# A change to a kernel

A Trainium2 kernel in Tile. Each change is traced through the code before it is run; then its result is given, and at the end why.

## The inputs

From the reference program:

~~~python
D_MODEL = 2048
BATCH = 1
SEQ = 256
DEPTH = 1
HEAD_DIM = 128
N_KV_HEADS = 4
DILATED_PATTERNS = ((128, 1), (512, 4), (2048, 16))
N_PATTERNS = len(DILATED_PATTERNS)
N_Q_HEADS = N_KV_HEADS * N_PATTERNS
Q_WIDTH = N_Q_HEADS * HEAD_DIM
KV_WIDTH = N_KV_HEADS * HEAD_DIM
ATTN_OUT_WIDTH = N_KV_HEADS * HEAD_DIM
ROT_DIMS = HEAD_DIM // 4
ROPE_THETA = 500000.0
LRU_WIDTH = D_MODEL - ATTN_OUT_WIDTH
LRU_BLOCK_WIDTH = 128
LRU_BLOCKS = LRU_WIDTH // LRU_BLOCK_WIDTH
CONV_WIDTH = 4
LRU_C = 8.0
IN_PROJ_WIDTH = Q_WIDTH + 2 * KV_WIDTH + 2 * LRU_WIDTH
D_FF = 256 * ((8 * D_MODEL // 3 + 255) // 256)
D_PLE = 256
LN_EPS = 1e-5
DEEPNORM_ALPHA = (2.0 * DEPTH) ** 0.25
DEEPNORM_BETA = (8.0 * DEPTH) ** -0.25
kernel_name = 'hybrid_rglru_dilated_attn_macaron_deepnorm'
~~~

The reference program's inputs, by name, type and shape:

~~~text
x: float32 [1, 256, 2048]
p: float32 [1, 1, 256, 256]
positions: int32 [1, 256]
ffn1_w_gate: float32 [1, 2048, 5632]
ffn1_w_up: float32 [1, 2048, 5632]
ffn1_w_down: float32 [1, 5632, 2048]
ln1_g: float32 [1, 2048]
ln1_b: float32 [1, 2048]
w_in: float32 [1, 2048, 5632]
conv_w: float32 [1, 4, 1536]
conv_b: float32 [1, 1536]
w_rgate: float32 [1, 12, 128, 128]
b_rgate: float32 [1, 1536]
w_igate: float32 [1, 12, 128, 128]
b_igate: float32 [1, 1536]
lru_lambda: float32 [1, 1536]
w_out: float32 [1, 2048, 2048]
ln2_g: float32 [1, 2048]
ln2_b: float32 [1, 2048]
ffn2_w_gate: float32 [1, 2048, 5632]
ffn2_w_up: float32 [1, 2048, 5632]
ffn2_w_down: float32 [1, 5632, 2048]
ln3_g: float32 [1, 2048]
ln3_b: float32 [1, 2048]
w_ple_proj: float32 [1, 256, 2048]
w_ple_gate: float32 [1, 2048, 2048]
~~~

## The kernel

This version passes the check below.

~~~python
import concourse.bass as bass
import concourse.tile as tile
from concourse import mybir
from concourse.masks import make_identity
F32 = mybir.dt.float32
F32R = mybir.dt.float32r
I32 = mybir.dt.int32
AF = mybir.ActivationFunctionType
ALU = mybir.AluOpType
AX = mybir.AxisListType
P = 128
D = 2048
S = 256
KB = D // P
FF = 5632
NCH = FF // 512
QW, KVW, LRU = 1536, 512, 1536
C_X = QW + 2 * KVW
C_Y = C_X + LRU
HOOKS = (4, 5, 6, 7)
D_PLE = 256
HD = 128
ALPHA = 2.0 ** 0.25
EPS = 1e-5
SCALE = HD ** -0.5
GELU_C = 2.0 * 0.7978845608028654
NEG = -1e30
TWO_PI_PARTS = (6.25, 0.03125, 1.9350051879882812e-3, 3.0199159819567529e-7)
MAGIC = 12582912.0
AHEAD = 7
SLOTS = 9
LINE = 16
PI_IN = 3.1415925
class Block:
    def __init__(self, tc, ins, out):
        self.tc, self.nc, self.i, self.out = tc, tc.nc, ins, out
        self.n = 0
    def tile(self, pool, shape, dt, tag):
        self.n += 1
        return pool.tile(shape, dt, tag=tag, name=f"{tag}_{self.n}")
    def wide(self, shape=(P, 4, 256), dt=F32):
        return self.tile(self.work, list(shape), dt, "w4")
    def wide_r(self, shape=(P, 4, 256)):
        return self.tile(self.work, list(shape), F32R, "w4")
    def narrow(self):
        return self.tile(self.work1, [P, 256], F32, "w1")
    def bank(self):
        return self.tile(self.psum, [P, 512], F32, "mm")
    def split(self, hi, lo, src, pool=False):
        self.nc.scalar.copy(hi, src)
        (self.nc.gpsimd if pool else self.nc.vector).tensor_tensor(lo, src, hi.bitcast(F32), op=ALU.subtract)
    def load(self, q):
        e = self.plan[q]
        if e.get("load"):
            e["load"]()
        e["raw"] = self.tile(self.wraw, [P, 2, 512], F32, "raw")
        for k in e["parts"]:
            self.nc.sync.dma_start(e["raw"][:, k, :], e["src"][:, k, :])
    def prepare_hi(self, q):
        while self.loaded < min(len(self.plan), q + 4):
            self.load(self.loaded)
            self.loaded += 1
        e = self.plan[q]
        if e.get("split"):
            e["split"]()
        if e["work"]:
            e["hi"], e["lo"] = self.wide_r((P, 2, 512)), self.wide_r((P, 2, 512))
        else:
            o = LINE if e["stationary"] else 0
            e["hi"] = self.tile(self.whi, [P, 1024 + 4 * LINE], F32R, "hi")[:, o:o + 1024].rearrange("p (k c) -> p k c", k=2)
            e["lo"] = self.tile(self.wlo, [P, 2, 512], F32R, "lo")
            self.live += 1
        for k in e["parts"]:
            self.nc.scalar.copy(e["hi"][:, k, :], e["raw"][:, k, :])
    def prepare_lo(self, q):
        e = self.plan[q]
        eng = self.nc.gpsimd if e["pool"] else self.nc.vector
        for k in e["parts"]:
            eng.tensor_tensor(e["lo"][:, k, :], e["raw"][:, k, :], e["hi"][:, k, :].bitcast(F32), op=ALU.subtract)
    def advance(self, need=0):
        end = min(self.limit, self.taken + AHEAD)
        while self.ready < end and (self.plan[self.ready]["work"] or self.live < SLOTS):
            self.prepare_hi(self.ready)
            self.ready += 1
            self.advance_lo(self.ready - 1 if self.taken else self.ready)
        self.advance_lo(min(need, self.ready))
    def advance_lo(self, end):
        while self.ready_lo < end:
            self.prepare_lo(self.ready_lo)
            self.ready_lo += 1
    def take(self):
        self.advance(self.taken + 1)
        e = self.plan[self.taken]
        self.taken += 1
        self.advance()
        return e
    def done(self, e):
        if not e["work"]:
            self.live -= 1
        self.advance()
    def step(self, queue):
        if queue:
            try:
                next(queue[0])
            except StopIteration:
                queue.pop(0)
    def tick_lru(self):
        self.step(self.lru_q)
    def tick(self):
        self.ticks += 1
        if self.ticks % 2:
            self.tick_lru()
        for queue in (self.att_q, self.gate_q, self.res_q):
            self.step(queue)
    def finish(self, queue):
        while queue:
            for _ in queue[0]:
                pass
            queue.pop(0)
    def make_plan(self):
        i = self.i
        plan = self.plan = []
        def add(w, r0, c0, n=1, **kw):
            for j in range(n):
                plan.append({"src": self.rows2(w, r0 + 256 * j, c0), "work": False, "pool": False,
                             "parts": [slice(0, 2)], "stationary": False, **kw})
        def ffn(name):
            g, u, d = (i[f"{name}_w_{v}"] for v in ("gate", "up", "down"))
            for c in range(NCH):
                add(g, 0, c * 512, 8, stationary=True)
                add(u, 0, c * 512, 8, stationary=True)
                if c:
                    down(d, (c - 1) * 512)
            down(d, (NCH - 1) * 512)
        def down(w, r0):
            for n in range(4):
                add(w, r0, n * 512, 2)
        w, wo = i["w_in"], i["w_out"]
        ffn("ffn1")
        for j in range(8):
            plan[j]["load"] = lambda j=j: self.load_x(j)
            plan[j]["split"] = lambda j=j: self.split_x(j)
            plan[16 + j]["load"] = lambda j=j: self.load_acc(j)
        plan[0]["parts"] = [slice(0, 1), slice(1, 2)]
        v0 = len(plan)
        add(w, 0, QW + KVW, 8)
        for g in range(3):
            add(w, 0, C_X + g * 512, 8, stationary=True)
        for h in range(4):
            add(w, 0, h * 512, 8)
        for g in range(3):
            add(w, 0, C_Y + g * 512, 8, stationary=True)
            down(wo, g * 512)
        down(wo, 3 * 512)
        f0 = len(plan)
        ffn("ffn2")
        p0 = len(plan)
        for n in range(4):
            add(i["w_ple_proj"], 0, n * 512)
        for n in range(4):
            add(i["w_ple_gate"], 0, n * 512, 8)
        for q in (v0, f0, p0):
            for e in plan[q:q + 3]:
                e["work"] = e["pool"] = True
        plan[p0]["load"], plan[p0]["split"] = self.load_p, self.split_p
        self.xraw = {}
        self.limit = len(plan)
        self.loaded = self.ready = self.ready_lo = self.taken = self.live = 0
        self.ticks = 0
        self.lru_q, self.att_q, self.gate_q, self.res_q = [], [], [], []
    def rows2(self, w, r0, c0):
        return w[r0:r0 + 256, c0:c0 + 512].rearrange("(k p) c -> p k c", p=P)
    def mm(self, out, lhsT, rhs, start, stop):
        self.nc.tensor.matmul(out, lhsT=lhsT, rhs=rhs, start=start, stop=stop, skip_group_check=True)
    def mm_stationary_w(self, bank, b, hi, lo, k, kb, tok, start, stop):
        bv = bank.rearrange("p (s t) -> p s t", s=2)
        c = slice(b * P, (b + 1) * P)
        self.mm(bv[:, :, tok], hi[:, k, c], self.xT[:, kb, :, tok], start, False)
        self.mm(bv[:, 0, tok], lo[:, k, c], self.xT[:, kb, 0, tok], False, stop)
    def mm_moving_w(self, bank, act, hi, lo, start, stop):
        ah, al = act
        self.mm(bank, ah, hi, start, False)
        self.mm(bank, ah, lo, False, False)
        self.mm(bank, al, hi, False, stop)
    def x_act(self, kb, t):
        ts = slice(t * P, (t + 1) * P)
        return self.xT[:, kb, 0, ts], self.xT[:, kb, 1, ts]
    def tokens_a(self, e, j, banks, tok, first, on_block=None):
        for b in range(4):
            for k in range(2):
                kb = 2 * j + k
                self.mm_stationary_w(banks[b], b, e["hi"], e["lo"], k, kb, tok, kb == 0 and first, kb == KB - 1)
            if on_block and j == 7:
                on_block(b, banks[b])
    def tokens_b(self, e, j, bank, t, cols=slice(0, 512)):
        for k in range(2):
            kb = 2 * j + k
            self.mm_moving_w(bank[:, cols], self.x_act(kb, t), e["hi"][:, k, cols], e["lo"][:, k, cols], kb == 0, kb == KB - 1)
    def group_a(self, on_block, boundary=False):
        banks = [self.bank() for _ in range(4)]
        if not boundary:
            for j in range(8):
                e = self.take()
                self.tokens_a(e, j, banks, slice(0, 256), True, on_block)
                self.done(e)
                self.tick()
            return
        es = []
        self.limit = self.taken + 8
        for j in range(8):
            es.append(self.take())
            self.tokens_a(es[j], j, banks, slice(0, P), True)
            if j == 1:
                self.advance_lo(self.ready)
            if j in HOOKS:
                self.ln_transpose(1, HOOKS.index(j))
        self.limit = len(self.plan)
        self.res_q.append(self.ln_residual())
        for j in range(8):
            self.tokens_a(es[j], j, banks, slice(P, 256), False, on_block)
            self.done(es[j])
            self.tick()
    def group_b(self, on_bank, boundary=False):
        if not boundary:
            banks = [self.bank() for _ in range(2)]
            for j in range(8):
                e = self.take()
                for t in range(2):
                    self.tokens_b(e, j, banks[t], t)
                self.done(e)
                self.tick()
            for t in range(2):
                on_bank(t, banks[t])
            return
        es = []
        bank = self.bank()
        self.limit = self.taken + 8
        for j in range(8):
            es.append(self.take())
            self.tokens_b(es[j], j, bank, 0)
            if j == 1:
                self.advance_lo(self.ready)
            if j in HOOKS:
                self.ln_transpose(1, HOOKS.index(j))
        self.limit = len(self.plan)
        self.res_q.append(self.ln_residual())
        bank1 = self.bank()
        for j in range(8):
            self.tokens_b(es[j], j, bank1, 1)
            self.done(es[j])
            self.tick()
        on_bank(0, bank)
        on_bank(1, bank1)
    def group_b_last(self, on_part):
        es = []
        bank = self.bank()
        for j in range(8):
            es.append(self.take())
            self.tokens_b(es[j], j, bank, 0)
        on_part(0, bank, slice(0, 512))
        for h in range(2):
            cols = slice(h * 256, h * 256 + 256)
            bank = self.bank()
            for j in range(8):
                self.tokens_b(es[j], j, bank, 1, cols)
            on_part(1, bank, cols)
    def evac_a(self, bank, dst):
        c = self.narrow()
        self.nc.scalar.copy(c, bank[:, 256:])
        self.nc.vector.tensor_tensor(dst, bank[:, :256], c, op=ALU.add)
    def into_acc(self, bank, t, n, first):
        a = self.acc[:, t, n * 512:(n + 1) * 512]
        if first:
            self.nc.vector.scalar_tensor_tensor(a, a, ALPHA, bank, op0=ALU.mult, op1=ALU.add)
        else:
            self.nc.vector.tensor_tensor(a, a, bank, op=ALU.add)
    def down_mm(self, acts, es, t, n, first, mid=None):
        ah, al = acts
        ts = slice(t * P, (t + 1) * P)
        bank = self.bank()
        for k in range(4):
            if k == 2 and mid:
                mid()
            e = es[k // 2]
            self.mm_moving_w(bank, (ah[:, k, ts], al[:, k, ts]), e["hi"][:, k % 2, :], e["lo"][:, k % 2, :], k == 0, k == 3)
        self.into_acc(bank, t, n, first)
    def down(self, acts, first):
        for n in range(4):
            es = [self.take(), self.take()]
            for t in range(2):
                self.down_mm(acts, es, t, n, first)
                self.tick()
            for e in es:
                self.done(e)
    def down_last(self, acts):
        es, st = [], [self.tile(self.small, [P, 4, 6], F32, "bst") for _ in range(2)]
        for n in range(4):
            es.append([self.take(), self.take()])
            self.down_mm(acts, es[n], 0, n, False)
            self.ln_stats(st[0], 0, n)
        self.ln_norm(st[0], 0)
        for n in range(4):
            self.down_mm(acts, es[n], 1, n, False, mid=(lambda: self.ln_transpose(0, 0)) if n == 1 else None)
            self.ln_stats(st[1], 1, n)
            if n < 3:
                for e in es[n]:
                    self.done(e)
            if n > 0:
                self.ln_transpose(0, n)
        self.ln_norm(st[1], 1)
        for e in es[3]:
            self.done(e)
    def ln_stats(self, st, t, n):
        self.nc.vector.bn_stats(st[:, n, :], self.acc[:, t, n * 512:(n + 1) * 512])
    def ln_norm(self, st, t):
        nc = self.nc
        mv = self.tile(self.small, [P, 2], F32, "mv")
        nc.vector.bn_aggr(mv, st)
        ve = self.tile(self.small, [P, 1], F32, "ve")
        nc.vector.tensor_scalar(ve, mv[:, 1:2], EPS, None, op0=ALU.add)
        rs = self.tile(self.small, [P, 1], F32, "rs")
        nc.gpsimd.tensor_tensor(rs, ve, self.mhalf, op=ALU.pow)
        for n in range(4):
            a = self.acc[:, t, n * 512:(n + 1) * 512]
            nc.vector.tensor_scalar(a, a, mv[:, 0:1], rs, op0=ALU.subtract, op1=ALU.mult)
    def ln_transpose(self, t, n):
        nc = self.nc
        ts = slice(t * P, (t + 1) * P)
        p0 = 96 + 32 * self.which
        bank = self.bank()
        z = self.tile(self.qk, [P, 4, P], F32, "qk")
        for q in range(4):
            kb = 4 * n + q
            nc.tensor.transpose(bank[:, q * P:(q + 1) * P], self.acc[:, t, kb * P:(kb + 1) * P], self.ident)
        for q in range(4):
            kb = 4 * n + q
            nc.scalar.activation(z[:, q, :], bank[:, q * P:(q + 1) * P], AF.Identity,
                                 bias=self.par[:, p0 + 16 + kb:p0 + 17 + kb], scale=self.par[:, p0 + kb:p0 + kb + 1])
        self.split(self.xT[:, 4 * n:4 * n + 4, 0, ts], self.xT[:, 4 * n:4 * n + 4, 1, ts], z)
    def ln_residual(self):
        nc, i = self.nc, self.i
        self.which += 1
        names = [f"ln{self.which}_{v}" for v in "gb"]
        for n in range(4):
            gb = self.wide((P, 2, 512))
            for q, v in enumerate(names):
                nc.sync.dma_start(gb[:, q, :], i[v][n * 512:(n + 1) * 512].partition_broadcast(P))
            for t in range(2):
                a = self.acc[:, t, n * 512:(n + 1) * 512]
                nc.gpsimd.tensor_tensor(a, a, gb[:, 0, :], op=ALU.mult)
                nc.gpsimd.tensor_tensor(a, a, gb[:, 1, :], op=ALU.add)
                yield
    def swiglu(self, boundary):
        nc = self.nc
        pend = None
        for c in range(NCH):
            gate = []
            def on_gate(b, bank):
                g = self.narrow()
                self.evac_a(bank, g)
                s = self.narrow()
                nc.scalar.activation(s, g, AF.Sigmoid)
                nc.vector.tensor_tensor(g, g, s, op=ALU.mult)
                gate.append(g)
            self.group_a(on_gate, boundary and c == 0)
            if c == 1 and not boundary:
                self.res_q.append(self.tables())
            ah, al = self.wide_r(), self.wide_r()
            def on_up(b, bank):
                u = self.narrow()
                self.evac_a(bank, u)
                nc.vector.scalar_tensor_tensor(u, gate[b], 0.5, u, op0=ALU.mult, op1=ALU.mult)
                self.split(ah[:, b, :], al[:, b, :], u)
            self.group_a(on_up)
            if pend is not None:
                self.down(pend, c == 1)
            pend = (ah, al)
        self.down_last(pend)
    def setup(self):
        nc, i = self.nc, self.i
        c = self.const
        self.ident = c.tile([P, P], F32, name="ident")
        make_identity(nc, self.ident)
        self.mhalf = c.tile([P, 1], F32, name="mhalf")
        nc.gpsimd.memset(self.mhalf, -0.5)
        self.par = c.tile([P, 192], F32, name="par")
        self.trig = c.tile([P, 2, 2, 16], F32, name="trig")
        self.dec = c.tile([P, 2, 12], F32, name="dec")
    def tables(self):
        nc, i = self.nc, self.i
        nc.sync.dma_start(self.par, i["par"])
        self.mask = self.const.tile([P, 3, 256], F32, name="mask")
        nc.sync.dma_start(self.mask, i["mask"])
        yield
        self.decay_table()
        yield
        self.rope_table()
    def rope_table(self):
        nc, i = self.nc, self.i
        tmp = self.narrow()
        pi = self.tile(self.small, [P, 2], I32, "posi")
        nc.gpsimd.dma_start(pi, i["pos"])
        pf = tmp[:, 96:98]
        nc.vector.tensor_copy(pf, pi)
        inv = tmp[:, 112:128]
        nc.gpsimd.dma_start(inv, i["inv"].partition_broadcast(P))
        ang, k, r = (tmp[:, 32 * q:32 * q + 32].rearrange("p (t f) -> p t f", t=2) for q in range(3))
        for q in range(2):
            nc.vector.tensor_scalar(ang[:, q, :], inv, pf[:, q:q + 1], None, op0=ALU.mult)
        nc.vector.tensor_scalar(k, ang, 0.15915494309189535, MAGIC, op0=ALU.mult, op1=ALU.add)
        nc.vector.tensor_scalar(k, k, MAGIC, None, op0=ALU.subtract)
        for n, part in enumerate(TWO_PI_PARTS):
            nc.vector.scalar_tensor_tensor(r, k, -part, r if n else ang, op0=ALU.mult, op1=ALU.add)
        nc.vector.tensor_scalar(r, r, PI_IN, -PI_IN, op0=ALU.min, op1=ALU.max)
        nc.scalar.activation(self.trig[:, 1], r, AF.Sin)
        nc.vector.tensor_scalar(k, r, -1.0, None, op0=ALU.mult)
        nc.vector.tensor_tensor(k, k, r, op=ALU.max)
        nc.vector.tensor_scalar(k, k, -1.0, 1.5707963267948966, op0=ALU.mult, op1=ALU.add)
        nc.scalar.activation(self.trig[:, 0], k, AF.Sin)
    def decay_table(self):
        nc = self.nc
        tmp = self.narrow()
        lam = self.par[:, 84:96]
        nl, z, s, s2, h = (tmp[:, 12 * q:12 * q + 12] for q in range(5))
        nc.vector.tensor_scalar(nl, lam, -1.0, None, op0=ALU.mult)
        nc.vector.tensor_tensor(z, nl, lam, op=ALU.max)
        nc.scalar.activation(z, z, AF.Exp, scale=-1.0)
        nc.vector.tensor_scalar(s, z, 2.0, None, op0=ALU.add)
        nc.vector.reciprocal(s, s)
        nc.vector.tensor_tensor(s, s, z, op=ALU.mult)
        nc.vector.tensor_tensor(s2, s, s, op=ALU.mult)
        nc.vector.tensor_scalar(h, s2, 1.0 / 17.0, None, op0=ALU.mult)
        for d in (15.0, 13.0, 11.0, 9.0, 7.0, 5.0, 3.0):
            nc.vector.scalar_tensor_tensor(h, h, 1.0 / d, s2, op0=ALU.add, op1=ALU.mult)
        nc.vector.scalar_tensor_tensor(h, h, 1.0, s, op0=ALU.add, op1=ALU.mult)
        nc.vector.tensor_scalar(nl, nl, 0.0, None, op0=ALU.max)
        nc.vector.scalar_tensor_tensor(h, h, 2.0, nl, op0=ALU.mult, op1=ALU.add)
        nc.vector.tensor_scalar(self.dec[:, 0, :], h, -8.0, None, op0=ALU.mult)
        nc.vector.tensor_scalar(self.dec[:, 1, :], h, -4.0, None, op0=ALU.mult)
    def lru(self, g, xb):
        nc, i = self.nc, self.i
        wg = self.wide((P, 2, 4, P))
        wr, wi = wg[:, 0], wg[:, 1]
        nc.gpsimd.dma_start(wr, i["w_rgate"][4 * g:4 * g + 4].rearrange("g i j -> i g j"))
        nc.gpsimd.dma_start(wi, i["w_igate"][4 * g:4 * g + 4].rearrange("g i j -> i g j"))
        xc = self.wide()
        w = lambda b, j: self.par[:, 4 * (4 * g + b) + j:4 * (4 * g + b) + j + 1]
        for bs in ((0, 1), (2, 3)):
            for b in bs:
                nc.vector.tensor_scalar(xc[:, b, :], xb[:, b, :], w(b, 3), self.par[:, 48 + 4 * g + b:49 + 4 * g + b],
                                        op0=ALU.mult, op1=ALU.add)
            for d in (1, 2, 3):
                for b in bs:
                    o = xc[:, b, d:]
                    nc.vector.scalar_tensor_tensor(o, xb[:, b, :256 - d], w(b, 3 - d), o, op0=ALU.mult, op1=ALU.add)
            yield
        yield
        r, ig = self.wide(), self.wide()
        for b in range(4):
            gb = 4 * g + b
            bank = self.bank()
            self.mm(bank[:, :256], wr[:, b, :], xc[:, b, :], True, True)
            self.mm(bank[:, 256:], wi[:, b, :], xc[:, b, :], True, True)
            nc.scalar.activation(r[:, b, :], bank[:, :256], AF.Sigmoid, bias=self.par[:, 60 + gb:61 + gb])
            nc.scalar.activation(ig[:, b, :], bank[:, 256:], AF.Sigmoid, bias=self.par[:, 72 + gb:73 + gb])
            if b % 2:
                yield
        nc.gpsimd.tensor_tensor(ig, ig, xc, op=ALU.mult)
        th = self.wide()
        for b in range(4):
            gb = 4 * g + b
            nc.scalar.activation(th[:, b, :], r[:, b, :], AF.Tanh, scale=self.dec[:, 1, gb:gb + 1])
        yield
        for b in range(4):
            gb = 4 * g + b
            nc.scalar.activation(r[:, b, :], r[:, b, :], AF.Exp, scale=self.dec[:, 0, gb:gb + 1])
        nc.scalar.activation(th, th, AF.Sqrt, scale=-1.0)
        yield
        nc.vector.scalar_tensor_tensor(th, r, 1.0, th, op0=ALU.add, op1=ALU.mult)
        yield
        nc.gpsimd.tensor_tensor(ig, ig, th, op=ALU.mult)
        yield
        hs = self.wide()
        for b in range(4):
            nc.vector.tensor_tensor_scan(hs[:, b, :], r[:, b, :], ig[:, b, :], 0.0, op0=ALU.mult, op1=ALU.add)
        self.hs.append(hs)
    def lru_gate(self, y, hs, rec):
        nc = self.nc
        ah, al = self.wide_r(), self.wide_r()
        rec.extend((ah, al))
        q = self.wide()
        nc.scalar.activation(q, y, AF.Square)
        nc.gpsimd.tensor_tensor(hs, y, hs, op=ALU.mult)
        yield
        nc.vector.tensor_scalar(q, q, 0.044715, 1.0, op0=ALU.mult, op1=ALU.add)
        nc.vector.tensor_tensor(q, q, y, op=ALU.mult)
        yield
        nc.scalar.activation(q, q, AF.Sigmoid, scale=GELU_C)
        yield
        nc.vector.tensor_tensor(q, hs, q, op=ALU.mult)
        yield
        nc.scalar.copy(ah, q)
        yield
        nc.vector.tensor_tensor(al, q, ah.bitcast(F32), op=ALU.subtract)
    def attention(self, h, qks):
        nc = self.nc
        for t in range(2):
            cs = self.trig[:, 0, t:t + 1, :].to_broadcast([P, 4, 16])
            sn = self.trig[:, 1, t:t + 1, :].to_broadcast([P, 4, 16])
            a = self.narrow().rearrange("p (q g f) -> p q g f", q=4, g=4)
            t1, t2 = qks[t][:, :, 0:16], qks[t][:, :, 16:32]
            nc.vector.tensor_tensor(a[:, 0], t1, cs, op=ALU.mult)
            nc.vector.tensor_tensor(a[:, 1], t2, sn, op=ALU.mult)
            nc.vector.tensor_tensor(a[:, 2], t2, cs, op=ALU.mult)
            nc.vector.tensor_tensor(a[:, 3], t1, sn, op=ALU.mult)
            nc.vector.tensor_tensor(t1, a[:, 0], a[:, 1], op=ALU.subtract)
            nc.vector.tensor_tensor(t2, a[:, 2], a[:, 3], op=ALU.add)
        yield
        qT = self.wide()
        for t in range(2):
            bank = self.bank()
            for g in range(4):
                nc.tensor.transpose(bank[:, g * P:(g + 1) * P], qks[t][:, g, :], self.ident)
            nc.scalar.copy(qT[:, :, t * P:(t + 1) * P], bank.rearrange("p (g t) -> p g t", g=4))
        yield
        prs, ps = [self.wide((P, 3, 256)) for _ in range(2)], [self.narrow() for _ in range(2)]
        for t in range(2):
            nk = (t + 1) * P
            for gs in ([0, 1, 2],) if t == 0 else ([0, 1], [2]):
                bank = self.bank()
                for q, g in enumerate(gs):
                    self.mm(bank[:, q * nk:(q + 1) * nk], qT[:, g, t * P:(t + 1) * P], qT[:, 3, :nk], True, True)
                bv = bank[:, :len(gs) * nk].rearrange("p (q k) -> p q k", k=nk)
                gv = slice(gs[0], gs[-1] + 1)
                nc.vector.tensor_tensor(prs[t][:, gv, :nk], bv, self.mask[:, gv, 256 - nk:], op=ALU.add)
        dens, mxs = ([self.tile(self.small, [P, 1], F32, n) for _ in range(2)] for n in ("den", "mx"))
        for t in range(2):
            nc.vector.tensor_reduce(mxs[t], prs[t][:, :, :(t + 1) * P], AX.XY, ALU.max)
            nc.vector.tensor_scalar(mxs[t], mxs[t], -SCALE, None, op0=ALU.mult)
        yield
        for t in range(2):
            pv = prs[t][:, :, :(t + 1) * P]
            nc.scalar.activation(pv, pv, AF.Exp, bias=mxs[t], scale=SCALE, accum_out=dens[t])
        yield
        for t in range(2):
            nk = (t + 1) * P
            pv, s = prs[t], ps[t][:, :nk]
            nc.vector.reciprocal(dens[t], dens[t])
            nc.vector.tensor_tensor(s, pv[:, 0, :nk], pv[:, 1, :nk], op=ALU.add)
            nc.vector.tensor_tensor(s, s, pv[:, 2, :nk], op=ALU.add)
            nc.vector.tensor_scalar(s, s, dens[t], None, op0=ALU.mult)
        yield
        bank = self.bank()
        nc.tensor.transpose(bank[:, 0:P], ps[0][:, :P], self.ident)
        nc.tensor.transpose(bank[:, P:2 * P], ps[1][:, :P], self.ident)
        nc.tensor.transpose(bank[:, 2 * P:3 * P], ps[1][:, P:], self.ident)
        pT = self.tile(self.qk, [P, 3 * P], F32, "qk")
        nc.scalar.copy(pT, bank[:, :3 * P])
        yield
        ob = self.bank()
        hc = slice(h * P, (h + 1) * P)
        self.mm(ob[:, :P], self.v[:, 0, hc], pT[:, :P], True, True)
        self.mm(ob[:, P:2 * P], self.v[:, 0, hc], pT[:, P:2 * P], True, False)
        self.mm(ob[:, P:2 * P], self.v[:, 1, hc], pT[:, 2 * P:], False, True)
        nc.scalar.copy(self.att[0][:, h, :], ob[:, :256])
        yield
        nc.vector.tensor_tensor(self.att[1][:, h, :], ob[:, :256], self.att[0][:, h, :].bitcast(F32), op=ALU.subtract)
    def channels(self):
        got = []
        def on_block(b, bank):
            if b == 0:
                got.append(self.wide())
            self.evac_a(bank, got[0][:, b, :])
        self.group_a(on_block)
        return got[0]
    def mixer(self):
        nc = self.nc
        self.v = self.wide((P, 2, 512))
        self.group_b(lambda t, bank: nc.scalar.copy(self.v[:, t, :], bank), boundary=True)
        self.hs = []
        for g in range(3):
            xb = self.channels()
            self.lru_q.append(self.lru(g, xb))
        for h in range(4):
            qks = []
            def on_bank(t, bank):
                qk = self.tile(self.qk, [P, 4, P], F32, "qk")
                nc.scalar.copy(qk, bank.rearrange("p (g c) -> p g c", g=4))
                qks.append(qk)
            self.group_b(on_bank)
            if h == 0:
                self.att = (self.wide_r(), self.wide_r())
            self.att_q.append(self.attention(h, qks))
        act = self.att
        for g in range(3):
            y = self.channels()
            self.finish(self.att_q)
            rec = []
            while len(self.hs) <= g:
                self.tick_lru()
            self.gate_q.append(self.lru_gate(y, self.hs[g], rec))
            self.down(act, g == 0)
            self.finish(self.gate_q)
            act = rec
        self.down_last(act)
    def ple_proj(self):
        nc, i = self.nc, self.i
        for n in range(4):
            e = self.take()
            o = self.wide((P, 2, 512))
            for t in range(2):
                ts = slice(t * P, (t + 1) * P)
                bank = self.bank()
                for k in range(2):
                    self.mm_moving_w(bank, (self.pT[:, k, ts], self.pT[:, 2 + k, ts]), e["hi"][:, k, :], e["lo"][:, k, :], k == 0, k == 1)
                nc.scalar.copy(o[:, t, :], bank)
            self.done(e)
            self.pp.append(o)
    def ple_out(self, n, store, t, bank, cols=slice(0, 512)):
        nc = self.nc
        w = cols.stop - cols.start
        c = slice(n * 512 + cols.start, n * 512 + cols.stop)
        s = self.tile(self.qk, [P, 512], F32, "qk")[:, :w]
        nc.scalar.activation(s, bank[:, cols], AF.Sigmoid)
        nc.vector.tensor_tensor(s, s, self.pp[n][:, t, cols], op=ALU.mult)
        nc.vector.tensor_tensor(s, s, self.acc[:, t, c], op=ALU.add)
        store.dma_start(self.out[t * P:(t + 1) * P, c], s)
    def ple_gate(self):
        for n in range(3):
            self.group_b(lambda t, bank: self.ple_out(n, self.nc.gpsimd, t, bank), boundary=n == 0)
        self.group_b_last(lambda t, bank, cols: self.ple_out(3, self.nc.sync, t, bank, cols))
    def load_x(self, j):
        if j % 2 == 0:
            self.xraw[j // 2] = self.wide()
        raw = self.xraw[j // 2][:, 2 * (j % 2):2 * (j % 2) + 2, :]
        self.nc.sync.dma_start(raw, self.i["xT"][j * 256:(j + 1) * 256].rearrange("(k p) t -> p k t", p=P))
    def split_x(self, j):
        raw = self.xraw[j // 2][:, 2 * (j % 2):2 * (j % 2) + 2, :]
        self.split(self.xT[:, 2 * j:2 * j + 2, 0, :], self.xT[:, 2 * j:2 * j + 2, 1, :], raw)
    def load_p(self):
        self.praw = self.narrow(), self.narrow()
        for k in range(2):
            self.nc.sync.dma_start(self.praw[k], self.i["pT"][k * P:(k + 1) * P, :])
    def split_p(self):
        self.pT, self.pp = self.wide_r(), []
        for k in range(2):
            self.split(self.pT[:, k, :], self.pT[:, 2 + k, :], self.praw[k])
    def load_acc(self, j):
        t, h = j % 2, j // 2
        cols = slice(h * 512, (h + 1) * 512)
        self.nc.sync.dma_start(self.acc[:, t, cols], self.i["x"][t * P:(t + 1) * P, cols])
    def build(self):
        tc = self.tc
        with (
            tc.tile_pool(name="wraw", bufs=5) as self.wraw,
            tc.tile_pool(name="whi", bufs=SLOTS) as self.whi,
            tc.tile_pool(name="wlo", bufs=SLOTS) as self.wlo,
            tc.tile_pool(name="work", bufs=12) as self.work,
            tc.tile_pool(name="const", bufs=1) as self.const,
            tc.tile_pool(name="small", bufs=2) as self.small,
            tc.tile_pool(name="work1", bufs=6) as self.work1,
            tc.tile_pool(name="qkp", bufs=3) as self.qk,
            tc.tile_pool(name="psum", bufs=8, space=bass.MemoryType.PSUM) as self.psum,
            tc.manual_schedule(),
        ):
            self.xT = self.const.tile([P, KB, 2, S], F32R, name="xT")
            self.acc = self.const.tile([P, 2, D], F32, name="acc")
            self.make_plan()
            self.setup()
            self.which = 0
            self.swiglu(False)
            self.mixer()
            self.swiglu(True)
            self.ple_proj()
            self.ple_gate()
_NAMES = ["ffn1_w_gate", "ffn1_w_up", "ffn1_w_down", "ln1_g", "ln1_b", "w_in", "w_rgate", "w_igate", "w_out",
          "ln2_g", "ln2_b", "ffn2_w_gate", "ffn2_w_up", "ffn2_w_down", "ln3_g", "ln3_b", "w_ple_proj", "w_ple_gate"]
def kernel(**inputs):
    import numpy as np
    import concourse.bacc as bacc
    from concourse.bass_utils import run_bass_kernel_spmd
    a = {n: np.ascontiguousarray(np.asarray(inputs[n])[0]) for n in _NAMES}
    x = np.asarray(inputs["x"])[0]
    a["x"] = np.ascontiguousarray(x)
    a["xT"] = np.ascontiguousarray(x.T)
    a["pT"] = np.ascontiguousarray(np.asarray(inputs["p"])[0, 0].T)
    a["pos"] = np.ascontiguousarray(np.asarray(inputs["positions"]).reshape(2, P).T)
    def col(v):
        return np.asarray(v)[0].reshape(12, P).T
    cw = np.asarray(inputs["conv_w"])[0].reshape(4, 12, P).transpose(2, 1, 0).reshape(P, 48)
    a["par"] = np.ascontiguousarray(np.concatenate(
        [cw] + [col(inputs[n]) for n in ("conv_b", "b_rgate", "b_igate", "lru_lambda")]
        + [np.asarray(inputs[f"ln{q}_{v}"])[0].reshape(KB, P).T for q in (1, 2, 3) for v in "gb"], axis=1))
    w = a["w_in"]
    qk = w[:, :2048].reshape(D, 4, 4, HD).swapaxes(1, 2).reshape(D, 2048)
    a["w_in"] = np.ascontiguousarray(np.concatenate([qk, w[:, 2048:]], axis=1))
    a["inv"] = (500000.0 ** (-np.arange(16) * (2.0 / 32))).astype(np.float32)
    dist = np.arange(P)[:, None] + P - np.arange(256)[None, :]
    keep = np.stack([(dist >= 0) & (dist % d == 0) & (dist <= w) for w, d in ((128, 1), (512, 4), (2048, 16))], axis=1)
    a["mask"] = np.where(keep, 0.0, NEG).astype(np.float32)
    nc = bacc.Bacc("TRN2", target_bir_lowering=False, num_devices=1)
    arrays, aps = {}, {}
    for n, v in a.items():
        arrays[f"in_{n}_dram"] = v
        aps[n] = nc.dram_tensor(f"in_{n}_dram", v.shape, mybir.dt.from_np(v.dtype), kind="ExternalInput").ap()
    out = nc.dram_tensor("out_0_dram", (S, D), F32, kind="ExternalOutput").ap()
    with tile.TileContext(nc) as tc:
        Block(tc, aps, out).build()
    r = run_bass_kernel_spmd(nc, [arrays], core_ids=[0])
    return np.asarray(r.results[0]["out_0_dram"]).reshape(1, S, D)
~~~

## The check

Each version is built for the chip and then run in the instruction-level simulator with its race detector on. The run must end, and the outputs must be finite and agree with the reference within bounds. A version can fail by a data race, a semaphore race, a deadlock, NaN or inf, wrong values, a read of memory that it has not written, or a refusal by the build. The simulator fills memory that was never written with NaN and refuses most reads of bytes that still belong to an earlier tile. Tile gives a tile its slot at its first write; tiles of one tag take their slots in the order in which the code first writes them, while other ready work may be reordered; a deadlock over slots is found when the kernel is built.

## Change 1, to the kernel above

~~~diff
--- before.py
+++ after.py
@@ -28,7 +28,9 @@
 TWO_PI_PARTS = (6.25, 0.03125, 1.9350051879882812e-3, 3.0199159819567529e-7)
 MAGIC = 12582912.0
 AHEAD = 7
-SLOTS = 9
+SLOTS = 8
+RAWS = 7
+ORDER = ("p1", "p2", "p5", "p3", "p6", "p7", "p4")
 LINE = 16
 PI_IN = 3.1415925
 class Block:
@@ -53,9 +55,18 @@
         e = self.plan[q]
         if e.get("load"):
             e["load"]()
+        if e.get("grows"):
+            return
         e["raw"] = self.tile(self.wraw, [P, 2, 512], F32, "raw")
         for k in e["parts"]:
             self.nc.sync.dma_start(e["raw"][:, k, :], e["src"][:, k, :])
+        if e.get("plus") is not None:
+            self.nc.gpsimd.dma_start(e["raw"], e["plus"], accum_op=ALU.add)
+    def grow(self, e):
+        n = e.get("next")
+        if n is not None:
+            n["raw"] = e["raw"]
+            self.nc.gpsimd.dma_start(n["raw"], n["src"], accum_op=ALU.add)
     def prepare_hi(self, q):
         while self.loaded < min(len(self.plan), q + 4):
             self.load(self.loaded)
@@ -77,6 +88,7 @@
         eng = self.nc.gpsimd if e["pool"] else self.nc.vector
         for k in e["parts"]:
             eng.tensor_tensor(e["lo"][:, k, :], e["raw"][:, k, :], e["hi"][:, k, :].bitcast(F32), op=ALU.subtract)
+        self.grow(e)
     def advance(self, need=0):
         end = min(self.limit, self.taken + AHEAD)
         while self.ready < end and (self.plan[self.ready]["work"] or self.live < SLOTS):
@@ -126,12 +138,34 @@
                              "parts": [slice(0, 2)], "stationary": False, **kw})
         def ffn(name):
             g, u, d = (i[f"{name}_w_{v}"] for v in ("gate", "up", "down"))
+            todo = []
             for c in range(NCH):
-                add(g, 0, c * 512, 8, stationary=True)
-                add(u, 0, c * 512, 8, stationary=True)
-                if c:
-                    down(d, (c - 1) * 512)
+                step = 1 if c == NCH - 1 else 2
+                for w in (g, u):
+                    for j in range(8):
+                        add(w, 256 * j, c * 512, stationary=True)
+                        if j % step == step - 1 and todo:
+                            todo.pop(0)()
+                if c % 2:
+                    todo = blocks(d, (c - 1) * 512, 0) + blocks(d, (c - 1) * 512, 2)
             down(d, (NCH - 1) * 512)
+        def blocks(w, r0, n):
+            chain = [None, None]
+            def entries(kind):
+                for j in range(2):
+                    r, c = r0 + 256 * j, n * 512
+                    at = {"p1": (0, 0), "p2": (512, 0), "p5": (0, 512), "p3": (512, 512),
+                          "p6": (512, 512), "p7": (0, 512), "p4": (512, 0)}[kind]
+                    add(w, r + at[0], c + at[1], kind=kind)
+                    e = plan[-1]
+                    if kind == "p7":
+                        e["plus"] = self.rows2(w, r + 512, c + 512)
+                    if kind in ("p5", "p6", "p4"):
+                        e["grows"] = True
+                        chain[j]["next"] = e
+                    if kind in ("p1", "p5", "p6"):
+                        chain[j] = e
+            return [lambda kind=kind: entries(kind) for kind in ORDER]
         def down(w, r0):
             for n in range(4):
                 add(w, r0, n * 512, 2)
@@ -196,7 +230,7 @@
         for k in range(2):
             kb = 2 * j + k
             self.mm_moving_w(bank[:, cols], self.x_act(kb, t), e["hi"][:, k, cols], e["lo"][:, k, cols], kb == 0, kb == KB - 1)
-    def group_a(self, on_block, boundary=False):
+    def group_a(self, on_block, boundary=False, step=2):
         banks = [self.bank() for _ in range(4)]
         if not boundary:
             for j in range(8):
@@ -204,6 +238,8 @@
                 self.tokens_a(e, j, banks, slice(0, 256), True, on_block)
                 self.done(e)
                 self.tick()
+                if j % step == step - 1:
+                    self.product()
             return
         es = []
         self.limit = self.taken + 8
@@ -292,6 +328,55 @@
                 self.tick()
             for e in es:
                 self.done(e)
+    def product(self):
+        if not self.products:
+            return
+        kind, n = self.products.pop(0)
+        if kind in ("p1", "p2", "p5"):
+            self.pbank[kind] = self.bank()
+        bank = self.pbank[{"p2": "p2", "p5": "p5", "p3": "p5"}.get(kind, "p1")]
+        f = self.forms[kind]
+        es = []
+        for j in range(2):
+            e = self.take()
+            assert e["kind"] == kind
+            es.append(e)
+            for k in range(2):
+                q = 2 * j + k
+                self.mm_moving_w(bank, (f[:, 0, q, :], f[:, 1, q, :]), e["hi"][:, k, :], e["lo"][:, k, :],
+                                 kind in ("p1", "p2", "p5") and q == 0, q == 3)
+        for t, h, op in {"p1": [(0, 0, ALU.add)], "p2": [(0, 0, ALU.add)], "p5": [(1, 1, ALU.subtract)],
+                         "p3": [(0, 1, ALU.subtract)], "p6": [(0, 1, ALU.subtract)],
+                         "p7": [(1, 1, ALU.subtract)], "p4": [(1, 0, ALU.add)]}[kind]:
+            a = self.acc[:, t, (n + h) * 512:(n + h + 1) * 512]
+            if (t, n + h) in self.untouched:
+                self.untouched.remove((t, n + h))
+                self.nc.vector.scalar_tensor_tensor(a, a, ALPHA, bank, op0=ALU.mult, op1=op)
+            else:
+                self.nc.vector.tensor_tensor(a, a, bank, op=op)
+        for e in es:
+            self.done(e)
+    def make_forms(self, h0, h1):
+        nc = self.nc
+        a, b = slice(0, P), slice(P, 256)
+        z = self.wide((P, 2, 4, P)), self.wide((P, 2, 4, P))
+        s1, s2, s3, s4 = z[0][:, 0], z[0][:, 1], z[1][:, 0], z[1][:, 1]
+        self.forms = {}
+        def put(kind, src):
+            f = self.forms[kind] = self.wide_r((P, 2, 4, P))
+            self.split(f[:, 0], f[:, 1], src)
+        put("p1", h0[:, :, a])
+        put("p2", h1[:, :, a])
+        nc.vector.tensor_tensor(s1, h1[:, :, b], h0[:, :, b], op=ALU.subtract)
+        put("p5", s1)
+        nc.vector.scalar_tensor_tensor(s2, s1, -1.0, h0[:, :, a], op0=ALU.mult, op1=ALU.subtract)
+        nc.vector.scalar_tensor_tensor(s4, s2, -1.0, h1[:, :, a], op0=ALU.mult, op1=ALU.subtract)
+        put("p3", s4)
+        put("p6", s2)
+        nc.vector.tensor_tensor(s3, h0[:, :, a], h0[:, :, b], op=ALU.subtract)
+        put("p7", s3)
+        put("p4", h1[:, :, b])
+        self.products = [(kind, n) for n in (0, 2) for kind in ORDER]
     def down_last(self, acts):
         es, st = [], [self.tile(self.small, [P, 4, 6], F32, "bst") for _ in range(2)]
         for n in range(4):
@@ -352,9 +437,13 @@
                 yield
     def swiglu(self, boundary):
         nc = self.nc
-        pend = None
+        self.products, self.pbank = [], {}
+        self.untouched = {(t, n) for t in range(2) for n in range(4)}
+        before = None
         for c in range(NCH):
             gate = []
+            last = c == NCH - 1
+            step = 1 if last else 2
             def on_gate(b, bank):
                 g = self.narrow()
                 self.evac_a(bank, g)
@@ -362,19 +451,23 @@
                 nc.scalar.activation(s, g, AF.Sigmoid)
                 nc.vector.tensor_tensor(g, g, s, op=ALU.mult)
                 gate.append(g)
-            self.group_a(on_gate, boundary and c == 0)
+            self.group_a(on_gate, boundary and c == 0, step)
             if c == 1 and not boundary:
                 self.res_q.append(self.tables())
-            ah, al = self.wide_r(), self.wide_r()
+            if last:
+                pend = self.wide_r(), self.wide_r()
+            else:
+                h = self.wide()
             def on_up(b, bank):
-                u = self.narrow()
+                u = self.narrow() if last else h[:, b, :]
                 self.evac_a(bank, u)
                 nc.vector.scalar_tensor_tensor(u, gate[b], 0.5, u, op0=ALU.mult, op1=ALU.mult)
-                self.split(ah[:, b, :], al[:, b, :], u)
-            self.group_a(on_up)
-            if pend is not None:
-                self.down(pend, c == 1)
-            pend = (ah, al)
+                if last:
+                    self.split(pend[0][:, b, :], pend[1][:, b, :], u)
+            self.group_a(on_up, step=step)
+            if c % 2:
+                self.make_forms(before, h)
+            before = h
         self.down_last(pend)
     def setup(self):
         nc, i = self.nc, self.i
@@ -575,6 +668,7 @@
         return got[0]
     def mixer(self):
         nc = self.nc
+        self.products = []
         self.v = self.wide((P, 2, 512))
         self.group_b(lambda t, bank: nc.scalar.copy(self.v[:, t, :], bank), boundary=True)
         self.hs = []
@@ -652,7 +746,7 @@
     def build(self):
         tc = self.tc
         with (
-            tc.tile_pool(name="wraw", bufs=5) as self.wraw,
+            tc.tile_pool(name="wraw", bufs=RAWS) as self.wraw,
             tc.tile_pool(name="whi", bufs=SLOTS) as self.whi,
             tc.tile_pool(name="wlo", bufs=SLOTS) as self.wlo,
             tc.tile_pool(name="work", bufs=12) as self.work,
~~~

### Trace

1. Hunks in order.
- `SLOTS` 9 to 8; new `RAWS = 7` and `ORDER`.
- `load` returns early for `grows` entries and adds an accumulating GpSimd DMA for `plus`.
- `grow` reuses `raw` for the next entry in a chain; `prepare_lo` calls it.
- `ffn` in the plan interleaves `blocks` entries with the gate/up entries.
- `group_a` calls `product` every `step` entries.
- `product` uses up to three "mm" banks and updates `acc`; `make_forms` uses nine "w4" tiles.
- `swiglu` keeps fp32 `h` tiles, and `pend` only for chunk 10.
- `mixer` clears `products`; the wraw pool gets 7 buffers.

2. Algebra. Let A11, A21 be `h0` on tokens a, b and A12, A22 be `h1` on a, b. B11 is at (0,0), B12 at (0,512), B21 at (512,0), B22 at (512,512). The chain holds B11, then B11+B12 (p5), then +B22 (p6), then +B21 (p4). p7 is B12 plus B22.
Forms: s1=A22-A21; s2=-s1-A11; s4=-s2-A12=A11+A22-A21-A12; s3=A11-A21.
- Tile (0,0) gets p1+p2 = A11B11+A12B21. Correct.
- Tile (0,1) gets -(p5+p3)-(p1+p6). p5+p6+p1 = -A11B12+(A21-A22-A11)B22; adding p3 leaves -A11B12-A12B22. Negated, correct.
- Tile (1,1) gets -p5-(p1+p6+p7). That sum is -A21B12-A22B22. Negated, correct.
- Tile (1,0) gets p1+p6+p7+p4 = A21B11-A22(B11+B12+B22)+A22(B11+B12+B22+B21) = A21B11+A22B21. Correct.

3. Which bank holds which sum? `{"p2": "p2", "p5": "p5", "p3": "p5"}.get(kind, "p1")` sends p6, p7, p4 to p1's bank, as the sums need. Start is set only for p1, p2, p5 at q == 0. Each owns a full 512-column bank tile, so no other `first_mm` touches its bits. Later matmuls with start False meet set bits and add, as the Trainium skill's PSUM page states; it gives `last_mm` no effect and allows a synchronised read mid-group. `skip_group_check=True` covers continuing after a stop.

4. ALPHA. `untouched` holds 8 pairs. Block n=0 touches (0,0),(1,1),(0,1),(1,0); n=2 touches columns 2 and 3. The first update of each is a*ALPHA op bank, also with subtract. Chunk pairs (0,1)...(8,9) all go through products, and chunk 10 through `down_last` with plain add. In ffn1 `load_acc` hangs on plan[16..23]. Chunk 0 fills 0-15 and chunk 1 gate fills 16-23, as `todo` is empty until chunk 1 ends. The first product is in chunk 2, after those loads.

5. Does the take order match the plan? After c=1 there are 14 items. Chunk 2 with step 2 pops 4+4=8, and chunk 3 pops the remaining 6 before the reset. `group_a` calls `product` at the same j. After c=9, chunk 10 with step 1 pops 14 of 16 chances. The boundary group does not call `product`, but it is c=0, where both lists are empty. `assert e["kind"] == kind` holds. `entries` is deferred by lambda and appends at pop time, so chain[j] holds p1 before p5 asks. The `w` in `ffn` is local and does not disturb `w_in`.

6. Is `raw` assigned before `prepare_hi` of p5? `grow` runs in `prepare_lo(p1)`, which trails hi by one entry. At step 1 the distance p1_0 to p5_0 is 6 (p1,p1,w,p2,p2,w,p5); at step 2 it is larger. p5 to p6 and p6 to p4 also have at least 6. So the name exists.

7. Data order on `raw`. `grow` writes bytes that the ScalarE copy and VectorE subtraction read; both are earlier accesses to the same tile and are tracked. The next hi copy reads after the accumulate, on the same tile. For p7, the sync DMA writes and the GpSimd accumulate reads and writes the same bytes. The Trainium skill's DMA page requires the first DMA's semaphore to be waited for; the tile dependency RAW/WAW supplies that. Accumulation is issued from GpSimd, the only engine permitted it. Both sides are fp32 [128,2,512], with no repeated destination.

8. Raw slots. `prepare_hi(q)` loads q+3 when lo is done through q-2, so entries q-1..q+3 are live: 5, matching the old bufs=5. A chain holds two p1 slots as well. Window w,w,p2,p2,w gives 5+2=7. Windows with p5, p6 or p4 hold fewer, since `grows` entries own no tile. Could the next block's p1 overlap? Window p4_0,p4_1,w,w,p1_0 gives 2+2+1=5. Maximum 7 = `RAWS`. A strict ring would deadlock, because more than seven raws are loaded between p1 and p4. However, slots come from a free pool, and in the passing mixer `v` and `att` outlive many "w4" tiles. Closed.

9. whi/wlo with 8 slots. `down_last` holds 8 taken entries: at the eighth take, 7 are held and 1 is ready, live = 8. No take follows until `done`. The `ple_gate` boundary and `group_b_last` also hold 8. Boundary groups at v0 and f0 hold only 5 live, 3 being work entries. `product` holds 2. Fits exactly.

10. "w4", 12 slots. In `make_forms`: before, h, two z, seven forms = 11. Old forms are finished by then: the last six products of chunk 3 end at up j=3, and `h` is first written at j=7. At chunk 2: seven forms minus released plus one h, at most 8. At chunk 10 all 14 products end at up j=5, before `pend` is written at j=7. Work entries (6) come in only during `down_last`, with pend 2. In ffn2 the residual's `gb` tiles go through 8 yields plus a final step around c=0 and the first tick of the next group, long before 11 is reached. The residual's writes to `acc` also precede chunk 2's products.

11. PSUM, 8 banks: four group banks, p1, and p2 or p5 (p5 can stay while p3 waits), at most 7. The old group's banks are evacuated at j=7, before the next group's first write. No shortage.

12. Space: wraw +2·4096 = +8192 bytes; whi -(1088·4)= -4352; wlo -4096. Net -256 bytes. Closed.

13. Shapes: `f[:, 0, q, :]` is [128,128]; q=2j+k matches rows 256j+128k+p and block b of `h`. `make_forms` operands are all [P,4,128] on VectorE/ScalarE in SBUF. The F32R outputs use the same `split`. Narrow tiles fall by one in `on_up`. Tick total of ffn1 stays even (176), so the LRU parity is kept.

14. Precision: sums of up to four weights and four activations are split hi/lo as before; dropped lo·lo terms grow only by a small factor.

15. No fault was found. The riskiest access is the accumulating DMA into a raw tile whose slot stays held over seven kinds. It is closed by `n["raw"] = e["raw"]`, which keeps it one tracked tile, and by the count of 7. Remaining doubt lies in exact-fit slots and the continued PSUM groups. The forecast is a pass.

Verdict before the run: it passes the check (chance of passing: 82 in 100).

### Result

The version deadlocked.

~~~text
DeadlockException: Deadlock detected!
Tile w1_3183_16526 (needed by I-16527, InstTensorCopy from kernel.py::305) is waiting for a slot of tag 'w1' of pool 'work1' (bufs=6); all of that tag's slots are held by w1_3097_16135, w1_3100_16146, w1_3103_16157, w1_3106_16168, w1_3174_16489, w1_3175_16490.
Tile raw_3203_16605 (needed by I-16606, InstDMACopy from kernel.py::62) is waiting for a slot of tag 'raw' of pool 'wraw' (bufs=7); all of that tag's slots are held by raw_3168_16464, raw_3171_16483, raw_3176_16493, raw_3179_16515, raw_3192_16567, raw_3195_16573, raw_3200_16599.
If the tiles on a line above must be live at the same time, raise bufs= for their tag or give some of them another tag.
  line 801, in kernel: with tile.TileContext(nc) as tc:
~~~

## Trying a fix

Six of the six "w1" slots are held. `w1_3097`, `w1_3100`, `w1_3103` and `w1_3106` lie three apart, as the last gate group's `g` tiles do; `w1_3174` and `w1_3175` are the pair made by `load_p`. `w1_3183` is the `c` of the first `on_up`, whose `u` also needs a slot. The change leaves only the 8 `down_last` entries between the last up group and `p0`. With U its first entry, `p0` is U+16. The eighth take prepares up to U+14 and loads up to U+17, before the evacuation. The "raw" line, tag of 7, is knock-on: the subtractions that free `raw_3168` stand behind the stalled evacuation. A repair must load `praw` after that evacuation, yet before `split_p`. Hanging it on `p0 + 2` does so and needs no space.

~~~diff
--- before.py
+++ after.py
@@ -197,5 +197,5 @@
             for e in plan[q:q + 3]:
                 e["work"] = e["pool"] = True
-        plan[p0]["load"], plan[p0]["split"] = self.load_p, self.split_p
+        plan[p0 + 2]["load"], plan[p0]["split"] = self.load_p, self.split_p
         self.xraw = {}
         self.limit = len(plan)
~~~

Entry `p0 + 2` is loaded by `prepare_hi` of `p0 - 1`, which the first take of `down_last` allows, after all four `on_up` calls. The evacuation then has four gates plus `u` and `c`, exactly 6. `split_p` still follows, in `prepare_hi` of `p0`. No pool grows. Remaining risk is a fault hidden until now: a race on the accumulating DMAs, or the accuracy of the combined weights. Neither shows in the code, so a pass is likely. Chance of passing: 84 in 100.

The patched version passed the check.

The run confirms that with `load_p` on `p0 + 2` the build ends and the outputs agree; the patched version was not run on a chip. The patch cures the fault: `u` and `c` no longer meet the praw pair. It gives up lead time of the praw loads, now issued one prepared entry before `split_p`. It does not show the tag `w1` to have room to spare: gates, `u` and `c` still fill all 6 slots. The indices of the try left out the six products, of two entries each, taken inside the up group. With U its first entry, `p0` is U+28, and the eighth up take prepares up to U+26 and loads up to U+29. All three shift by 12, so the conclusion stands, and `load_p` fires already at the seventh take. The try also said that a repair must move the load. That is too strict: the message also names a larger `bufs` or another tag.

## Why change 1 failed

A tag's slots must cover all tiles that are live at once, and a load hook counts from the moment it fires. The rule comes from the message and the code. Before the change, 16 entries followed the last up entry, so `load_p` fired only in the down products, after every `on_up` had released its gate tile. Nothing else kept the praw pair away from the gates: `bufs=6` fits one group's gates, `u` and `c`, and no more.

On a chip. The build stops while the instructions are being ordered, so no program exists and nothing reaches a chip.

The trace in hindsight. No step visited `load_p` or counted the tag "w1". Step 13 said "Narrow tiles fall by one in `on_up`", but `u = self.narrow() if last else h[:, b, :]` keeps the narrow tile in chunk 10, the chunk that fails. Steps 8, 9, 10 and 11 counted raw, hi/lo, "w4" and PSUM, and left out "w1".

Step 10 placed the work entries in `down_last`. That holds for their hi/lo tiles, but loading runs three entries further ahead than preparing, and `load_p` allocates at load time. From `AHEAD = 7` and `self.loaded < min(len(self.plan), q + 4)`, load reach is taken+9. The new plan puts `p0` at taken+9 after the j == 6 take, against taken+17 before. The patched version moves the hook to `p0 + 2`, which that reach meets only at the first take of `down_last`.

To carry over. When a change reorders or shortens a prefetched plan, recompute where each load hook now fires, including the extra load distance, and recount every tag that hook allocates from against the tiles live at that point.
